# A change to a kernel

A Trainium2 kernel in raw Bass. Each change is traced through the code before it is run; then its result is given, and at the end why.

## The inputs

From the reference program:

~~~python
D_MODEL = 1024
BATCH = 1
SEQ = 256
DEPTH = 2
N_MIXERS = 2
N_CONV_LAYERS = (DEPTH + 1) // 2
N_ATTN_LAYERS = DEPTH // 2
D_FF = 2816
CONV_WIDTH = 31
DIFF_HEAD_DIM = 64
N_DIFF_HEADS = D_MODEL // (2 * DIFF_HEAD_DIM)
Q_BLOCK = 128
EPS = 1e-6
kernel_name = "hybrid_conformer_conv_diff_attn_macaron"
_drawn_inputs = setup_inputs
def setup_inputs(seed: int = 0) -> dict:
    key = jax.random.key(seed)
    ks = jax.random.split(key, 24)
    D, F, W, H, d = D_MODEL, D_FF, CONV_WIDTH, N_DIFF_HEADS, DIFF_HEAD_DIM
    NC, NA = N_CONV_LAYERS, N_ATTN_LAYERS
    nrm = lambda k, shape, s: jax.random.normal(k, shape, jnp.float32) * s
    gain = lambda k, shape: 1.0 + nrm(k, shape, 0.02)
    return {
        "x": nrm(ks[0], (BATCH, SEQ, D), 1.0),
        "ffn_norm": gain(ks[1], (DEPTH, 2, D)),
        "ffn_w_in": nrm(ks[2], (DEPTH, 2, D, 2 * F), D ** -0.5),
        "ffn_w_out": nrm(ks[3], (DEPTH, 2, F, D), F ** -0.5),
        "mix_norm": gain(ks[4], (DEPTH, D)),
        "conv_w_in": nrm(ks[5], (NC, D, 2 * D), D ** -0.5),
        "conv_b_in": nrm(ks[6], (NC, 2 * D), 0.02),
        "conv_dw": nrm(ks[7], (NC, W, D), W ** -0.5),
        "conv_dw_b": nrm(ks[8], (NC, D), 0.02),
        "conv_ln_g": gain(ks[9], (NC, D)),
        "conv_ln_b": nrm(ks[10], (NC, D), 0.02),
        "conv_w_out": nrm(ks[11], (NC, D, D), D ** -0.5),
        "conv_b_out": nrm(ks[12], (NC, D), 0.02),
        "attn_w_qkv": nrm(ks[13], (NA, D, 3 * D), D ** -0.5),
        "attn_q_norm": gain(ks[14], (NA, d)),
        "attn_k_norm": gain(ks[15], (NA, d)),
        "attn_lq1": nrm(ks[16], (NA, d), 0.1),
        "attn_lk1": nrm(ks[17], (NA, d), 0.1),
        "attn_lq2": nrm(ks[18], (NA, d), 0.1),
        "attn_lk2": nrm(ks[19], (NA, d), 0.1),
        "attn_subln_g": gain(ks[20], (NA, 2 * d)),
        "attn_w_out": nrm(ks[21], (NA, D, D), D ** -0.5),
    }
def setup_inputs(seed=0):
    import zlib
    import numpy as np
    out = dict(_drawn_inputs(seed))
    spreads = {}
    factors = {'ffn_norm': 3.373,
     'mix_norm': 2.917,
     'conv_b_in': 3.73,
     'conv_ln_g': 3.484,
     'conv_ln_b': 3.742,
     'attn_q_norm': 7.459,
     'attn_k_norm': 7.827,
     'attn_subln_g': 6.488}
    for name, (base, spread) in spreads.items():
        noise = np.random.default_rng([zlib.crc32(name.encode()), seed]).standard_normal(out[name].shape)
        drawn = base * np.exp(spread * noise) if base else spread * noise
        out[name] = __import__('jax').numpy.asarray(drawn.astype(out[name].dtype))
    for name, factor in factors.items():
        out[name] = (out[name] * factor).astype(out[name].dtype)
    return out
~~~

## The kernel

This version passes the check below. Parts that the changes do not touch are left out, as marked.

~~~python
import math
from contextlib import ExitStack
import numpy as np
import concourse.bass as bass
from concourse import mybir
ALU = mybir.AluOpType
ACT = mybir.ActivationFunctionType
F32 = mybir.dt.float32
F32R = mybir.dt.float32r
AX_X = mybir.AxisListType.X
P = 128
D = 1024
T = 256
TT = T // P
KT = D // P
F = 2816
W = 31
PAD = W - 1
H = 8
DH = 64
EPS = 1e-6
DEPTH = 2
LAMBDA_INIT = 0.8 - 0.6 * math.exp(-0.3 * 1)
HUGE = 3e38
FAR = 1e36
CH = 256
FCH = F // CH
BANK = 512
UNIT = 2048
HALF = UNIT // 2
RAW = 3
RING = 6
AHEAD = 4
MIX = 7552
VK = 3
ROWS = W + 3
PC = 64
GROUPS = (D - VK * P) // PC
SHIFTS = 16
LAG = SHIFTS - 1
HALVES = 2 * GROUPS
HALF_COLS = SHIFTS * PC
DIAG_RING = 4
STAGES = [("ffn", 0, 0, FCH), ("conv", 0, 0, 2 * D // BANK), ("ffn", 0, 1, FCH),
          ("ffn", 1, 0, FCH), ("attn", 1, 0, 3 * D // BANK), ("ffn", 1, 1, FCH)]
SECOND = {"ffn": FCH, "conv": KT // 2, "attn": KT // 2}
UNIT0, CHUNK0, OUT0, FFN0 = [], [], [], []
_u = _c = _o = _f = 0
for _kind, _, _, _chunks in STAGES:
# ... lines 50 to 57 left out
UNITS = _u
CONV, ATTN = 1, 4
POWERS = [("turn", 0, 0), ("turn", 1, 0), ("ln", 0, 0), ("turn", 2, 0), ("turn", 3, 0), ("turn", 4, 0)] \
    + [("qk", m, t) for m in range(4) for t in range(TT)] \
    + [("out", g, t) for g in range(2) for t in range(TT)] + [("turn", 5, 0)]
POWER_AT = {key: n for n, key in enumerate(POWERS)}
GROUP = 4
QKV_CHUNKS = [0, 2, 4, 1, 3, 5]
Q_OR_K = [0, 1, 3, 4]
STEPS = H * TT
EARLY = 4
TAPS_DONE = [VK * W - EARLY - 2, VK * W - EARLY - 1, VK * W]
def trunk(nc, x, ffn_norm, mix_norm, conv_b_in, conv_b_out,
          attn_q_norm, attn_k_norm, attn_lq1, attn_lk1, attn_lq2, attn_lk2, attn_subln_g,
          shape_consts, conv_table, conv_diags, units, out):
    with ExitStack() as ctx:
        def sb(name, shape, dt=F32):
            return ctx.enter_context(nc.sbuf_tensor(name, shape, dt))
        def sem(name):
            return ctx.enter_context(nc.semaphore(name))
        raw = [sb(f"raw{i}", [P, UNIT]) for i in range(RAW)]
        w_hi = [sb(f"w_hi{i}", [P, UNIT], F32R) for i in range(RING)]
        w_lo = [sb(f"w_lo{i}", [P, UNIT], F32R) for i in range(RING)]
        xs = sb("xs", [P, TT, D])
        xg = sb("xg", [P, TT, D])
        gain = sb("gain", [P, 2, D])
        a_hi = sb("a_hi", [P, KT, T], F32R)
        a_lo = sb("a_lo", [P, KT, T], F32R)
        h_hi = sb("h_hi", [P, 2, 2, T], F32R)
        h_lo = sb("h_lo", [P, 2, 2, T], F32R)
        hs = sb("hs", [P, 2, TT, CH])
        hid, sil = hs[:, 0, :, :], hs[:, 1, :, :]
        consts = sb("consts", [P, P + 2 * P])
        ident = consts[:, 0:P]
        dist = consts[:, P:3 * P]
        ss = sb("ss", [P, 6, TT, 2])
        rstd = sb("rstd", [P, 6, TT])
        msq = sb("msq", [P, 6, TT])
# ... lines 96 to 99 left out
        acc = ctx.enter_context(nc.psum_tensor("acc", [P, 4, BANK], F32))
        pg = ctx.enter_context(nc.psum_tensor("pg", [P, 2, BANK], F32))
        pt = ctx.enter_context(nc.psum_tensor("pt", [P, 2, BANK], F32))
# ... lines 103 to 110 left out
        cv = mix[:, at:at + KT * T].rearrange("p (k n) -> p k n", k=KT)
# ... lines 112 to 127 left out
        at += 1
        assert at <= MIX
        b_in = xg
        at = 0
        qT = mix[:, at:at + H * T].rearrange("p (h n) -> p h n", h=H)
        at += H * T
        kT = mix[:, at:at + H * T].rearrange("p (h n) -> p h n", h=H)
# ... lines 135 to 159 left out
        raw_ready = [sem(f"raw_ready{i}") for i in range(RAW)]
        hi_done = sem("hi_done")
        lo_done = sem("lo_done")
        unit_begun = sem("unit_begun")
        x_loaded = [sem(f"x_loaded{t}") for t in range(TT)]
        consts_loaded = sem("consts_loaded")
        gain0_loaded = sem("gain0_loaded")
        gain_loaded = [sem("gain_loaded0"), sem("gain_loaded1")]
        x_ready = sem("x_ready")
        xg_ready = sem("xg_ready")
        turned = sem("turned")
        a_hi_done = sem("a_hi_done")
        a_lo_done = sem("a_lo_done")
# ... lines 173 to 178 left out
        chunk_out = sem("chunk_out")
        hid_turned = sem("hid_turned")
        h_hi_done = sem("h_hi_done")
# ... lines 182 to 225 left out
        block = ctx.enter_context(nc.Block())
        def sums(g):
            return acc[:, 2 + g % 2, 0:P]
        def by_parity(j):
            return (pg, pt)[j // 2][:, j % 2, :].rearrange("p (i n) -> p i n", i=2)
        @block.sync
        def _(sp):
            def load(n):
                if n >= RAW:
                    sp.wait_ge(lo_done, 2 * (n - RAW + 1))
                sp.dma_start(raw[n % RAW][:, :], units[n]).then_inc(raw_ready[n % RAW], 16)
            for t in range(TT):
                sp.dma_start(xs[:, t, :], x[0, t * P:(t + 1) * P, :]).then_inc(x_loaded[t], 16)
            for n in range(UNITS):
                load(n)
            for half in range(2):
                for t in range(TT):
                    sp.wait_ge(x_ready, 4 * 5 + 2 * half + t + 1)
                    sp.dma_start(out[0, t * P:(t + 1) * P, half * BANK:(half + 1) * BANK],
                                 xs[:, t, half * BANK:(half + 1) * BANK]).then_inc(out_stored, 16)
            sp.wait_ge(out_stored, 16 * 4)
        @block.gpsimd
        def _(pool):
            gains = [ffn_norm[0, 0], mix_norm[0], ffn_norm[0, 1], ffn_norm[1, 0], mix_norm[1], ffn_norm[1, 1]]
            def load_gain(n):
                pool.dma_start(gain[:, n % 2, :], gains[n].partition_broadcast(P)).then_inc(gain_loaded[n % 2], 16)
# ... lines 252 to 259 left out
            for n, (kind, a, t) in enumerate(POWERS):
# ... lines 261 to 268 left out
                pool.wait_ge(mean_done, n + 1)
                nc.gpsimd.tensor_tensor(dst, src, exponent[:, 0:src.shape[-1]], ALU.pow).then_inc(power_done, 1)
                if kind == "turn" and a == 0:
                    pool.wait_ge(hi_done, 2 * 8)
                    load_gain(1)
                    pool.dma_start(table, conv_table).then_inc(table_loaded, 16)
                    pool.dma_start(b_out, conv_b_out[0].partition_broadcast(P)).then_inc(b_out_loaded, 16)
                if kind == "turn" and a < 4:
                    pool.wait_ge(xg_ready, 4 * (a + 1))
                    load_gain(a + 2)
                if kind == "turn" and a == 0:
                    for h in range(DIAG_RING):
# ... lines 281 to 295 left out
        def _(pe):
            def unit_ready(n, i=0):
                pe.wait_ge(lo_done, 2 * (n + 1) + i * 2 * RING)
# ... lines 299 to 307 left out
                    if ends is not None:
                        mm.then_inc(ends, 1)
            def first_unit(n, part, banks, hooks={}, i=0, norm=None):
                if n:
                    unit_ready(n, i)
                else:
                    pe.wait_ge(lo_done, 1)
                hi, lo = w_hi[n % RING], w_lo[n % RING]
                pieces = [(k, t) for k in range(4) for t in range(TT)]
                if norm is not None:
                    pieces.sort(key=lambda piece: piece[1])
                for j, (k, t) in enumerate(pieces):
                    if j in hooks:
                        hooks[j]()
                    if norm is not None and k == 0:
                        pe.wait_ge(a_lo_done, 4 * norm + 2 * part + t + 1)
                    if n == 0 and j == 2:
                        unit_ready(n)
                    kt = 4 * part + k
                    cols = slice(k * BANK, (k + 1) * BANK)
                    tok = slice(t * P, (t + 1) * P)
                    end = kt == KT - 1
                    products([banks[t]], a_hi[:, kt, tok], a_lo[:, kt, tok], [(hi[:, cols], lo[:, cols])],
                             kt == 0, end, j == 0, chunk_done if end else None)
            def second_unit(s, n, left, first, last, hooks={}, i=0, by_tile=False):
                unit_ready(n, i)
                hi, lo = w_hi[n % RING], w_lo[n % RING]
                def part(k, t, halves, end, begins):
                    s_hi, s_lo = left(k)
                    tok = slice(t * P, (t + 1) * P)
                    moves = [(hi[:, k * D + h * BANK:k * D + (h + 1) * BANK],
                              lo[:, k * D + h * BANK:k * D + (h + 1) * BANK]) for h in halves]
                    products([acc[:, 2 * t + h, :] for h in halves], s_hi[:, tok], s_lo[:, tok], moves,
                             first and k == 0, end, begins, acc_done if end else None)
                if last:
                    for h in range(2):
                        for t in range(TT):
                            if h == t == 1 and s + 1 < len(STAGES):
                                turn(s + 1, 0, 0)
                            for k in range(2):
                                part(k, t, (h,), k == 1, h == t == k == 0)
                else:
                    pieces = [(k, t) for k in range(2) for t in range(TT)]
                    if by_tile:
                        pieces.sort(key=lambda piece: piece[1])
                    for j, (k, t) in enumerate(pieces):
                        if j in hooks:
                            hooks[j]()
                        part(k, t, (0, 1), False, j == 0)
            def turn(r, half, t):
                pe.wait_ge(xg_ready, 4 * r + 2 * half + t + 1)
                if half:
                    pe.wait_ge(a_lo_done, 4 * r + t + 1)
                for k in range(4):
                    mm = pe.transpose(pt[:, t, k * P:(k + 1) * P],
                                      xg[:, t, half * BANK + k * P:half * BANK + (k + 1) * P], ident)
                mm.then_inc(turned, 1)
            def enter(s, banks):
                turn(s, 0, 1)
                first_unit(UNIT0[s], 0, banks, {5: lambda: turn(s, 1, 0), 6: lambda: turn(s, 1, 1)}, norm=s)
                first_unit(UNIT0[s] + 1, 1, banks, norm=s)
            def ffn(s):
                f, u, o0 = FFN0[s], UNIT0[s], OUT0[s]
                banks = [pg[:, t, :] for t in range(TT)]
                banks0 = [acc[:, 2 * t, :] for t in range(TT)]
                def turn_hidden(c, i=0):
                    pe.wait_ge(chunk_out, 2 * (o0 + c + 1) + i * 4)
                    for k in range(2):
                        for t in range(TT):
                            mm = pe.transpose(pt[:, 0, (2 * k + t) * P:(2 * k + t + 1) * P],
                                              hid[:, t, k * P:(k + 1) * P], ident)
                    mm.then_inc(hid_turned, 1)
                def hidden_ready(c, i=0):
                    pe.wait_ge(h_lo_done, FCH * f + c + 1 + i * 2)
                def left(slot):
                    return lambda k: (h_hi[:, slot, k, :], h_lo[:, slot, k, :])
                enter(s, banks0)
                def chunk(c, b, i, first):
                    if c > 1:
                        pe.wait_ge(chunk_out, 2 * (o0 + c) + i * 4)
                    n = u + 2 + 3 * (c - 1)
                    first_unit(n, 0, banks, {4: lambda: turn_hidden(c - 1, 0)} if first else {}, i)
                    first_unit(n + 1, 1, banks, {}, i)
                    hidden_ready(c - 1, i)
                    second_unit(s, n + 2, left((c - 1) % 2), first, False, {2: lambda: turn_hidden(c, i)}, i)
                chunk(1, 1, 0, True)
                chunk(2, 0, 0, False)
                with pe.Fori(0, (FCH - 3) // 2) as i:
                    chunk(3, 1, i, False)
                    chunk(4, 0, i, False)
                hidden_ready(FCH - 1)
                second_unit(s, u + 32, left((FCH - 1) % 2), False, True)
            def a_left(w):
                return lambda k: (a_hi[:, 2 * w + k, :], a_lo[:, 2 * w + k, :])
# ... lines 402 to 478 left out
            def attn(s):
# ... lines 480 to 580 left out
                second_unit(s, u + 14, a_left(2), False, False,
                            {1: lambda: turn_o(1, 1), 2: lambda: pe.wait_ge(o_lo_done, 4)}, by_tile=True)
                second_unit(s, u + 15, a_left(3), False, True)
            pe.wait_ge(consts_loaded, 16)
            turn(0, 0, 0)
            for s, (kind, _, _, _) in enumerate(STAGES):
                {"ffn": ffn, "conv": conv, "attn": attn}[kind](s)
        @block.scalar
        def _(act):
            def round_half(n, half, i=0):
                if half == 0:
                    act.wait_ge(raw_ready[n % RAW], 16 * (n // RAW + 1) + i * (16 * RING // RAW))
                    if n >= RING:
                        act.wait_ge(unit_begun, n - RING + 2 + i * RING)
                cols = slice(half * HALF, (half + 1) * HALF)
                nc.scalar.copy(w_hi[n % RING][:, cols], raw[n % RAW][:, cols]).then_inc(hi_done, 1)
            def tick(n, i=0, mid=None):
                if n + AHEAD < UNITS:
                    round_half(n + AHEAD, 0, i)
                if mid is not None:
                    mid()
                if n + AHEAD < UNITS:
                    round_half(n + AHEAD, 1, i)
            def turn(r, half, t):
                act.wait_ge(turned, 4 * r + 2 * half + t + 1)
                nc.scalar.copy(a_hi[:, 4 * half:4 * half + 4, t * P:(t + 1) * P],
                               pt[:, t, :].rearrange("p (k n) -> p k n", k=4)).then_inc(a_hi_done, 1)
            def square(r, half, t):
                if r == 0:
                    act.wait_ge(x_loaded[t], 16)
                else:
                    act.wait_ge(x_ready, 4 * (r - 1) + 2 * half + t + 1)
                if 4 * r + 2 * half + t >= 2:
                    act.wait_ge(ss_done, 4 * r + 2 * half + t - 1)
                nc.scalar.activation(junk[:, t, :], xs[:, t, half * BANK:(half + 1) * BANK], ACT.Square,
                                     accum_out=ss[:, r, t, half:half + 1]).then_inc(ss_done, 1)
            def enter(s):
                n = UNIT0[s] + AHEAD
                for half in range(2):
                    for t in range(TT):
                        turn(s, half, t)
                    for t in range(TT):
                        square(s, half, t)
                    round_half(n, half)
            def ffn(s):
                f, u, c0 = FFN0[s], UNIT0[s], CHUNK0[s]
                def gate(c, i=0):
                    for t in range(TT):
                        act.wait_ge(chunk_done, 2 * (c0 + c) + t + 1 + i * 4)
                        src = pg[:, t, 0:CH] if c else acc[:, 2 * t, 0:CH]
                        nc.scalar.activation(sil[:, t, :], src, ACT.Silu,
                                             scale=rstd[:, s, t:t + 1]).then_inc(silu_done, 1)
                def hidden(c, i=0):
                    act.wait_ge(hid_turned, FCH * f + c + 1 + i * 2)
                    nc.scalar.copy(h_hi[:, c % 2, :, :].rearrange("p k n -> p (k n)"), pt[:, 0, :]).then_inc(h_hi_done, 1)
                if s == 0:
                    for half in range(2):
                        for t in range(TT):
                            square(s, half, t)
                    for t in range(TT):
                        turn(s, 0, t)
                    for n in range(3):
                        round_half(n, 0)
                        round_half(n, 1)
                    for t in range(TT):
                        turn(s, 1, t)
                    round_half(3, 0)
                    round_half(3, 1)
                    tick(u)
                else:
                    enter(s)
                if s:
                    tick(u + 1)
                act.wait_ge(power_done, POWER_AT["turn", s, 0] + 1)
                gate(0)
                if s == 0:
                    tick(u + 1)
                tick(u + 2, 0, lambda: hidden(0))
                def chunk(c, i, skip_first):
                    n = u + 2 + 3 * (c - 1)
                    if not skip_first:
                        tick(n, i)
                    tick(n + 1, i)
                    gate(c, i)
                    tick(n + 2, i, lambda: hidden(c, i))
                chunk(1, 0, True)
                chunk(2, 0, False)
                peel = s == len(STAGES) - 1
                with act.Fori(0, (FCH - 3) // 2 - peel) as i:
                    chunk(3, i, False)
                    chunk(4, i, False)
                if peel:
                    chunk(FCH - 2, 0, False)
                    chunk(FCH - 1, 0, False)
                tick(u + 32)
            def conv(s):
                u, c0 = UNIT0[s], CHUNK0[s]
# ... lines 678 to 731 left out
            def attn(s):
# ... lines 733 to 757 left out
                def set_bias(h):
                    if h >= 2:
                        act.wait_ge(mx_done, 2 * h - 2)
                    nc.scalar.activation(bias[:, h % 2, :], dist, ACT.Copy, scale=-2.0 ** (-8.0 * (h + 1) / H)).then_inc(bias_set, 1)
# ... lines 762 to 797 left out
                tick(u + 1)
                act.wait_ge(lam_sum, 1)
                nc.scalar.activation(lsum, lsum, ACT.Exp).then_inc(lam_exp, 1)
                set_bias(0)
                set_bias(1)
                tick(u + 2)
                act.wait_ge(power_done, POWER_AT["turn", s, 0] + 1)
                take(0)
                tick(u + 3)
# ... lines 807 to 861 left out
                round_o(1, 1)
                tick(u + 14)
                tick(u + 15)
            act.dma_start(gain[:, 0, :], ffn_norm[0, 0].partition_broadcast(P)).then_inc(gain0_loaded, 16)
            act.dma_start(consts[:, :], shape_consts).then_inc(consts_loaded, 16)
            for s, (kind, _, _, _) in enumerate(STAGES):
                {"ffn": ffn, "conv": conv, "attn": attn}[kind](s)
        @block.vector
        def _(dve):
# ... lines 871 to 875 left out
            def power_ready(*key):
                dve.wait_ge(power_done, POWER_AT[key] + 1)
            def rest_half(n, half, i=0):
                dve.wait_ge(hi_done, 2 * n + half + 1 + i * 2 * RING)
                cols = slice(half * HALF, (half + 1) * HALF)
                nc.vector.tensor_tensor(w_lo[n % RING][:, cols], raw[n % RAW][:, cols],
                                        w_hi[n % RING][:, cols].bitcast(F32), ALU.subtract).then_inc(lo_done, 1)
            def tick(n, i=0, mid=None):
                if n + AHEAD < UNITS:
                    rest_half(n + AHEAD, 0, i)
                if mid is not None:
                    mid()
                if n + AHEAD < UNITS:
                    rest_half(n + AHEAD, 1, i)
            def update(r, half, t, scale):
                cols = slice(half * BANK, (half + 1) * BANK)
                dve.wait_ge(acc_done, 4 * (r - 1) + 2 * half + t + 1)
                nc.vector.scalar_tensor_tensor(out=xs[:, t, cols], in0=acc[:, 2 * t + half, :], scalar=scale,
                                               in1=xs[:, t, cols], op0=ALU.mult, op1=ALU.add).then_inc(x_ready, 1)
            def times_gain(r, half, t):
                cols = slice(half * BANK, (half + 1) * BANK)
                if r:
                    dve.wait_ge(x_ready, 4 * (r - 1) + 2 * half + t + 1)
                    dve.wait_ge(gain_loaded[r % 2], 16 * ((r + 1) // 2))
                else:
                    dve.wait_ge(x_loaded[t], 16)
                    dve.wait_ge(gain0_loaded, 16)
                nc.vector.tensor_tensor(xg[:, t, cols], xs[:, t, cols], gain[:, r % 2, cols], ALU.mult).then_inc(xg_ready, 1)
            def turn_rest(r, half, t):
                dve.wait_ge(a_hi_done, 4 * r + 2 * half + t + 1)
                dst = (slice(None), slice(4 * half, 4 * half + 4), slice(t * P, (t + 1) * P))
                nc.vector.tensor_tensor(a_lo[dst], pt[:, t, :].rearrange("p (k n) -> p k n", k=4),
                                        a_hi[dst].bitcast(F32), ALU.subtract).then_inc(a_lo_done, 1)
            def token_factors(r):
                dve.wait_ge(ss_done, 4 * (r + 1))
                link(nc.vector.tensor_tensor(msq[:, r, :], ss[:, r, :, 0], ss[:, r, :, 1], ALU.add))
                nc.vector.tensor_scalar(msq[:, r, :], msq[:, r, :], 1.0 / D, EPS, ALU.mult, ALU.add).then_inc(mean_done, 1)
            def enter(s, scale):
                if s == 0:
                    for half in range(2):
                        for t in range(TT):
                            times_gain(s, half, t)
                    for t in range(TT):
                        turn_rest(s, 0, t)
                    for n in range(3):
                        rest_half(n, 0)
                        rest_half(n, 1)
                    for t in range(TT):
                        turn_rest(s, 1, t)
                    token_factors(s)
                    rest_half(3, 0)
                    rest_half(3, 1)
# ... lines 928 to 940 left out
                token_factors(s)
                rest_half(n, 1)
            def ffn(s):
                f, u, c0 = FFN0[s], UNIT0[s], CHUNK0[s]
                def gated(c, i=0):
                    for t in range(TT):
                        dve.wait_ge(silu_done, 2 * (FCH * f + c) + t + 1 + i * 4)
                        src = pg[:, t, CH:2 * CH] if c else acc[:, 2 * t, CH:2 * CH]
                        nc.vector.scalar_tensor_tensor(out=hid[:, t, :], in0=src,
                                                       scalar=rstd[:, s, t:t + 1], in1=sil[:, t, :],
                                                       op0=ALU.mult, op1=ALU.mult).then_inc(chunk_out, 1)
                def hidden(c, i=0):
                    dve.wait_ge(h_hi_done, FCH * f + c + 1 + i * 2)
                    nc.vector.tensor_tensor(h_lo[:, c % 2, :, :].rearrange("p k n -> p (k n)"), pt[:, 0, :],
                                            h_hi[:, c % 2, :, :].rearrange("p k n -> p (k n)").bitcast(F32),
                                            ALU.subtract).then_inc(h_lo_done, 1)
                if s:
                    tick(u + 1)
                power_ready("turn", s, 0)
                gated(0)
                if s == 0:
                    tick(u + 1)
                tick(u + 2, 0, lambda: hidden(0))
                def chunk(c, i, skip_first):
                    n = u + 2 + 3 * (c - 1)
                    if not skip_first:
                        tick(n, i)
                    tick(n + 1, i)
                    gated(c, i)
                    tick(n + 2, i, lambda: hidden(c, i))
                chunk(1, 0, True)
                chunk(2, 0, False)
                peel = s == len(STAGES) - 1
                with dve.Fori(0, (FCH - 3) // 2 - peel) as i:
                    chunk(3, i, False)
                    chunk(4, i, False)
                if peel:
                    chunk(FCH - 2, 0, False)
                    chunk(FCH - 1, 0, False)
                tick(u + 32)
            def conv(s):
                u, c0 = UNIT0[s], CHUNK0[s]
# ... lines 983 to 1185 left out
NAMES = ["x", "ffn_norm", "mix_norm", "conv_b_in", "conv_b_out", "attn_q_norm", "attn_k_norm", "attn_lq1",
# ... lines 1187 to 1195 left out
    for s, (kind, layer, which, chunks) in enumerate(STAGES):
# ... lines 1197 to 1220 left out
def kernel(**inputs):
# ... lines 1222 to 1224 left out
    arrays, args = {}, []
    for name in NAMES:
        a = np.ascontiguousarray(inputs[name])
        arrays[f"in_{name}"] = a
        args.append(nc.dram_tensor(f"in_{name}", a.shape, mybir.dt.from_np(a.dtype), kind="ExternalInput").ap())
    away = np.arange(P)[:, None] + P - np.arange(2 * P)[None, :]
    consts = np.concatenate([np.eye(P), np.where(away < 0, FAR, away)], axis=1).astype(np.float32)
    arrays["in_consts"] = consts
    args.append(nc.dram_tensor("in_consts", consts.shape, F32, kind="ExternalInput").ap())
    table, spread = conv_layouts(*(np.asarray(inputs[n])[0] for n in ("conv_dw", "conv_dw_b", "conv_ln_g", "conv_ln_b")))
    for name, a in (("in_conv_table", table), ("in_conv_diags", spread)):
        arrays[name] = a
        args.append(nc.dram_tensor(name, a.shape, mybir.dt.from_np(a.dtype), kind="ExternalInput").ap())
# ... lines 1238 to 1240 left out
    args.append(nc.dram_tensor("in_units", a.shape, F32, kind="ExternalInput").ap())
    y = nc.dram_tensor("out_y", (1, T, D), F32, kind="ExternalOutput").ap()
# ... lines 1243 to 1245 left out
~~~

## The check

Each version is built for the chip and then run in the instruction-level simulator with its race detector on. The run must end, and the outputs must be finite and agree with the reference within bounds. A version can fail by a data race, a semaphore race, a deadlock, NaN or inf, wrong values, a read of memory that it has not written, or a refusal by the build. The simulator fills memory that was never written with NaN and refuses most reads of bytes that still belong to an earlier tile.

## Change 1, to the kernel above

~~~diff
--- before.py
+++ after.py
@@ -31,6 +31,8 @@
 RAW = 3
 RING = 6
 AHEAD = 4
+PIECED = 2
+WARM = (7, 4)
 MIX = 7552
 VK = 3
 ROWS = W + 3
@@ -69,7 +71,7 @@
 TAPS_DONE = [VK * W - EARLY - 2, VK * W - EARLY - 1, VK * W]
 def trunk(nc, x, ffn_norm, mix_norm, conv_b_in, conv_b_out,
           attn_q_norm, attn_k_norm, attn_lq1, attn_lk1, attn_lq2, attn_lk2, attn_subln_g,
-          shape_consts, conv_table, conv_diags, units, out):
+          shape_first, shape_dist, conv_table, conv_diags, units, out):
     with ExitStack() as ctx:
         def sb(name, shape, dt=F32):
             return ctx.enter_context(nc.sbuf_tensor(name, shape, dt))
@@ -87,9 +89,10 @@
         h_lo = sb("h_lo", [P, 2, 2, T], F32R)
         hs = sb("hs", [P, 2, TT, CH])
         hid, sil = hs[:, 0, :, :], hs[:, 1, :, :]
-        consts = sb("consts", [P, P + 2 * P])
-        ident = consts[:, 0:P]
-        dist = consts[:, P:3 * P]
+        first = sb("first", [P, P + KT])
+        ident = first[:, 0:P]
+        gain0 = first[:, P:P + KT]
+        dist = sb("dist", [P, 2 * P])[:, :]
         ss = sb("ss", [P, 6, TT, 2])
         rstd = sb("rstd", [P, 6, TT])
         msq = sb("msq", [P, 6, TT])
@@ -128,6 +131,7 @@
         at += 1
         assert at <= MIX
         b_in = xg
+        hT = cv[:, 0:2, :]
         at = 0
         qT = mix[:, at:at + H * T].rearrange("p (h n) -> p h n", h=H)
         at += H * T
@@ -161,9 +165,15 @@
         hi_done = sem("hi_done")
         lo_done = sem("lo_done")
         unit_begun = sem("unit_begun")
-        x_loaded = [sem(f"x_loaded{t}") for t in range(TT)]
-        consts_loaded = sem("consts_loaded")
-        gain0_loaded = sem("gain0_loaded")
+        x_loaded = [[sem(f"x_loaded{half}{t}") for t in range(TT)] for half in range(2)]
+        first_loaded = sem("first_loaded")
+        dist_loaded = sem("dist_loaded")
+        warm_set = sem("warm_set")
+        quarter_ready = [[sem(f"quarter_ready{n}{k}") for k in range(4)] for n in range(PIECED)]
+        even_hi_done = sem("even_hi_done")
+        even_lo_done = sem("even_lo_done")
+        tile_hi_done = sem("tile_hi_done")
+        tile_lo_done = sem("tile_lo_done")
         gain_loaded = [sem("gain_loaded0"), sem("gain_loaded1")]
         x_ready = sem("x_ready")
         xg_ready = sem("xg_ready")
@@ -234,9 +244,23 @@
                 if n >= RAW:
                     sp.wait_ge(lo_done, 2 * (n - RAW + 1))
                 sp.dma_start(raw[n % RAW][:, :], units[n]).then_inc(raw_ready[n % RAW], 16)
-            for t in range(TT):
-                sp.dma_start(xs[:, t, :], x[0, t * P:(t + 1) * P, :]).then_inc(x_loaded[t], 16)
-            for n in range(UNITS):
+            def load_quarter(n, k):
+                cols = slice(k * BANK, (k + 1) * BANK)
+                sp.dma_start(raw[n][:, cols], units[n][:, cols]).then_inc(quarter_ready[n][k], 16)
+            def load_x(half, t):
+                cols = slice(half * BANK, (half + 1) * BANK)
+                sp.dma_start(xs[:, t, cols], x[0, t * P:(t + 1) * P, cols]).then_inc(x_loaded[half][t], 16)
+            load_x(0, 0)
+            load_quarter(0, 0)
+            load_quarter(0, 1)
+            load_x(0, 1)
+            load_quarter(0, 2)
+            load_quarter(0, 3)
+            load_x(1, 0)
+            load_x(1, 1)
+            for k in range(4):
+                load_quarter(1, k)
+            for n in range(PIECED, UNITS):
                 load(n)
             for half in range(2):
                 for t in range(TT):
@@ -271,10 +295,12 @@
                 if kind == "turn" and a == 0:
                     pool.wait_ge(hi_done, 2 * 8)
                     load_gain(1)
+                    pool.dma_start(dist[:, :], shape_dist).then_inc(dist_loaded, 16)
                     pool.dma_start(table, conv_table).then_inc(table_loaded, 16)
                     pool.dma_start(b_out, conv_b_out[0].partition_broadcast(P)).then_inc(b_out_loaded, 16)
                 if kind == "turn" and a < 4:
-                    pool.wait_ge(xg_ready, 4 * (a + 1))
+                    if a:
+                        pool.wait_ge(xg_ready, 4 * a)
                     load_gain(a + 2)
                 if kind == "turn" and a == 0:
                     for h in range(DIAG_RING):
@@ -308,21 +334,30 @@
                     if ends is not None:
                         mm.then_inc(ends, 1)
             def first_unit(n, part, banks, hooks={}, i=0, norm=None):
-                if n:
+                early = norm == 0
+                if n >= 4:
                     unit_ready(n, i)
-                else:
-                    pe.wait_ge(lo_done, 1)
                 hi, lo = w_hi[n % RING], w_lo[n % RING]
                 pieces = [(k, t) for k in range(4) for t in range(TT)]
-                if norm is not None:
+                if early:
+                    pieces.sort(key=lambda piece: (piece[0] // 2, piece[1]))
+                elif norm is not None:
                     pieces.sort(key=lambda piece: piece[1])
                 for j, (k, t) in enumerate(pieces):
                     if j in hooks:
                         hooks[j]()
-                    if norm is not None and k == 0:
+                    if early:
+                        block = 2 * part + t
+                        if k == 3:
+                            pe.wait_ge(a_lo_done, block + 1)
+                        else:
+                            pe.wait_ge(tile_lo_done, 3 * block + k + 1)
+                    elif norm is not None and k == 0:
                         pe.wait_ge(a_lo_done, 4 * norm + 2 * part + t + 1)
-                    if n == 0 and j == 2:
-                        unit_ready(n)
+                    if early and k % 2 == 0:
+                        pe.wait_ge(even_lo_done, 2 * n + k // 2 + 1)
+                    elif n < 4:
+                        pe.wait_ge(lo_done, 2 * n + k // 2 + 1)
                     kt = 4 * part + k
                     cols = slice(k * BANK, (k + 1) * BANK)
                     tok = slice(t * P, (t + 1) * P)
@@ -355,14 +390,26 @@
                             hooks[j]()
                         part(k, t, (0, 1), False, j == 0)
             def turn(r, half, t):
-                pe.wait_ge(xg_ready, 4 * r + 2 * half + t + 1)
+                if r:
+                    pe.wait_ge(xg_ready, 4 * (r - 1) + 2 * half + t + 1)
+                else:
+                    pe.wait_ge(x_loaded[half][t], 16)
                 if half:
                     pe.wait_ge(a_lo_done, 4 * r + t + 1)
                 for k in range(4):
                     mm = pe.transpose(pt[:, t, k * P:(k + 1) * P],
-                                      xg[:, t, half * BANK + k * P:half * BANK + (k + 1) * P], ident)
+                                      (xg if r else xs)[:, t, half * BANK + k * P:half * BANK + (k + 1) * P], ident)
                 mm.then_inc(turned, 1)
+            def warm_up(count):
+                for _ in range(count):
+                    pe.matmul(pg[:, 0, :], h_hi[:, 0, 0, 0:P], h_hi[:, 0, :, :].rearrange("p k n -> p (k n)"),
+                              start=True, stop=True)
             def enter(s, banks):
+                if s == 0:
+                    first_unit(0, 0, banks, {2: lambda: turn(0, 0, 1), 4: lambda: turn(0, 1, 0)}, norm=0)
+                    turn(0, 1, 1)
+                    first_unit(1, 1, banks, norm=0)
+                    return
                 turn(s, 0, 1)
                 first_unit(UNIT0[s], 0, banks, {5: lambda: turn(s, 1, 0), 6: lambda: turn(s, 1, 1)}, norm=s)
                 first_unit(UNIT0[s] + 1, 1, banks, norm=s)
@@ -370,8 +417,9 @@
                 f, u, o0 = FFN0[s], UNIT0[s], OUT0[s]
                 banks = [pg[:, t, :] for t in range(TT)]
                 banks0 = [acc[:, 2 * t, :] for t in range(TT)]
-                def turn_hidden(c, i=0):
-                    pe.wait_ge(chunk_out, 2 * (o0 + c + 1) + i * 4)
+                def turn_last():
+                    c = FCH - 1
+                    pe.wait_ge(chunk_out, 2 * (o0 + c + 1))
                     for k in range(2):
                         for t in range(TT):
                             mm = pe.transpose(pt[:, 0, (2 * k + t) * P:(2 * k + t + 1) * P],
@@ -382,19 +430,21 @@
                 def left(slot):
                     return lambda k: (h_hi[:, slot, k, :], h_lo[:, slot, k, :])
                 enter(s, banks0)
-                def chunk(c, b, i, first):
+                def chunk(c, i, first, last=False):
                     if c > 1:
                         pe.wait_ge(chunk_out, 2 * (o0 + c) + i * 4)
                     n = u + 2 + 3 * (c - 1)
-                    first_unit(n, 0, banks, {4: lambda: turn_hidden(c - 1, 0)} if first else {}, i)
+                    first_unit(n, 0, banks, {}, i)
                     first_unit(n + 1, 1, banks, {}, i)
                     hidden_ready(c - 1, i)
-                    second_unit(s, n + 2, left((c - 1) % 2), first, False, {2: lambda: turn_hidden(c, i)}, i)
-                chunk(1, 1, 0, True)
-                chunk(2, 0, 0, False)
-                with pe.Fori(0, (FCH - 3) // 2) as i:
-                    chunk(3, 1, i, False)
-                    chunk(4, 0, i, False)
+                    second_unit(s, n + 2, left((c - 1) % 2), first, False, {2: turn_last} if last else {}, i)
+                chunk(1, 0, True)
+                chunk(2, 0, False)
+                with pe.Fori(0, (FCH - 3) // 2 - 1) as i:
+                    chunk(3, i, False)
+                    chunk(4, i, False)
+                chunk(FCH - 2, 0, False)
+                chunk(FCH - 1, 0, False, True)
                 hidden_ready(FCH - 1)
                 second_unit(s, u + 32, left((FCH - 1) % 2), False, True)
             def a_left(w):
@@ -581,15 +631,18 @@
                 second_unit(s, u + 14, a_left(2), False, False,
                             {1: lambda: turn_o(1, 1), 2: lambda: pe.wait_ge(o_lo_done, 4)}, by_tile=True)
                 second_unit(s, u + 15, a_left(3), False, True)
-            pe.wait_ge(consts_loaded, 16)
+            pe.wait_ge(warm_set, 1)
+            warm_up(WARM[0])
+            pe.wait_ge(first_loaded, 16)
             turn(0, 0, 0)
+            warm_up(WARM[1])
             for s, (kind, _, _, _) in enumerate(STAGES):
                 {"ffn": ffn, "conv": conv, "attn": attn}[kind](s)
         @block.scalar
         def _(act):
             def round_half(n, half, i=0):
                 if half == 0:
-                    act.wait_ge(raw_ready[n % RAW], 16 * (n // RAW + 1) + i * (16 * RING // RAW))
+                    act.wait_ge(raw_ready[n % RAW], 16 * (n // RAW + (n % RAW >= PIECED)) + i * (16 * RING // RAW))
                     if n >= RING:
                         act.wait_ge(unit_begun, n - RING + 2 + i * RING)
                 cols = slice(half * HALF, (half + 1) * HALF)
@@ -607,7 +660,7 @@
                                pt[:, t, :].rearrange("p (k n) -> p k n", k=4)).then_inc(a_hi_done, 1)
             def square(r, half, t):
                 if r == 0:
-                    act.wait_ge(x_loaded[t], 16)
+                    act.wait_ge(x_loaded[half][t], 16)
                 else:
                     act.wait_ge(x_ready, 4 * (r - 1) + 2 * half + t + 1)
                 if 4 * r + 2 * half + t >= 2:
@@ -630,20 +683,41 @@
                         src = pg[:, t, 0:CH] if c else acc[:, 2 * t, 0:CH]
                         nc.scalar.activation(sil[:, t, :], src, ACT.Silu,
                                              scale=rstd[:, s, t:t + 1]).then_inc(silu_done, 1)
-                def hidden(c, i=0):
+                def hidden(c, i=0, last=False):
                     act.wait_ge(hid_turned, FCH * f + c + 1 + i * 2)
-                    nc.scalar.copy(h_hi[:, c % 2, :, :].rearrange("p k n -> p (k n)"), pt[:, 0, :]).then_inc(h_hi_done, 1)
+                    nc.scalar.copy(h_hi[:, c % 2, :, :].rearrange("p k n -> p (k n)"),
+                                   pt[:, 0, :] if last else hT.rearrange("p k n -> p (k n)")).then_inc(h_hi_done, 1)
                 if s == 0:
+                    def tile(half, t, k):
+                        act.wait_ge(turned, 2 * half + t + 1)
+                        kt = 4 * half + k
+                        nc.scalar.activation(a_hi[:, kt, t * P:(t + 1) * P], pt[:, t, k * P:(k + 1) * P], ACT.Copy,
+                                             scale=gain0[:, kt:kt + 1]).then_inc(a_hi_done if k == 3 else tile_hi_done, 1)
+                    def quarter(n, k):
+                        act.wait_ge(quarter_ready[n][k], 16)
+                        cols = slice(k * BANK, (k + 1) * BANK)
+                        nc.scalar.copy(w_hi[n][:, cols], raw[n][:, cols]).then_inc(hi_done if k % 2 else even_hi_done, 1)
+                    act.wait_ge(first_loaded, 16)
+                    tile(0, 0, 0)
+                    quarter(0, 0)
+                    tile(0, 0, 1)
+                    quarter(0, 1)
+                    tile(0, 0, 2)
+                    tile(0, 0, 3)
+                    for k in range(4):
+                        tile(0, 1, k)
+                    quarter(0, 2)
+                    quarter(0, 3)
+                    for t in range(TT):
+                        for k in range(4):
+                            tile(1, t, k)
+                    for k in range(4):
+                        quarter(1, k)
+                    round_half(2, 0)
+                    round_half(2, 1)
                     for half in range(2):
                         for t in range(TT):
                             square(s, half, t)
-                    for t in range(TT):
-                        turn(s, 0, t)
-                    for n in range(3):
-                        round_half(n, 0)
-                        round_half(n, 1)
-                    for t in range(TT):
-                        turn(s, 1, t)
                     round_half(3, 0)
                     round_half(3, 1)
                     tick(u)
@@ -656,22 +730,20 @@
                 if s == 0:
                     tick(u + 1)
                 tick(u + 2, 0, lambda: hidden(0))
-                def chunk(c, i, skip_first):
+                def chunk(c, i, skip_first, last=False):
                     n = u + 2 + 3 * (c - 1)
                     if not skip_first:
                         tick(n, i)
                     tick(n + 1, i)
                     gate(c, i)
-                    tick(n + 2, i, lambda: hidden(c, i))
+                    tick(n + 2, i, lambda: hidden(c, i, last))
                 chunk(1, 0, True)
                 chunk(2, 0, False)
-                peel = s == len(STAGES) - 1
-                with act.Fori(0, (FCH - 3) // 2 - peel) as i:
+                with act.Fori(0, (FCH - 3) // 2 - 1) as i:
                     chunk(3, i, False)
                     chunk(4, i, False)
-                if peel:
-                    chunk(FCH - 2, 0, False)
-                    chunk(FCH - 1, 0, False)
+                chunk(FCH - 2, 0, False)
+                chunk(FCH - 1, 0, False, True)
                 tick(u + 32)
             def conv(s):
                 u, c0 = UNIT0[s], CHUNK0[s]
@@ -798,6 +870,7 @@
                 tick(u + 1)
                 act.wait_ge(lam_sum, 1)
                 nc.scalar.activation(lsum, lsum, ACT.Exp).then_inc(lam_exp, 1)
+                act.wait_ge(dist_loaded, 16)
                 set_bias(0)
                 set_bias(1)
                 tick(u + 2)
@@ -862,8 +935,7 @@
                 round_o(1, 1)
                 tick(u + 14)
                 tick(u + 15)
-            act.dma_start(gain[:, 0, :], ffn_norm[0, 0].partition_broadcast(P)).then_inc(gain0_loaded, 16)
-            act.dma_start(consts[:, :], shape_consts).then_inc(consts_loaded, 16)
+            act.dma_start(first[:, :], shape_first).then_inc(first_loaded, 16)
             for s, (kind, _, _, _) in enumerate(STAGES):
                 {"ffn": ffn, "conv": conv, "attn": attn}[kind](s)
         @block.vector
@@ -894,12 +966,8 @@
                                                in1=xs[:, t, cols], op0=ALU.mult, op1=ALU.add).then_inc(x_ready, 1)
             def times_gain(r, half, t):
                 cols = slice(half * BANK, (half + 1) * BANK)
-                if r:
-                    dve.wait_ge(x_ready, 4 * (r - 1) + 2 * half + t + 1)
-                    dve.wait_ge(gain_loaded[r % 2], 16 * ((r + 1) // 2))
-                else:
-                    dve.wait_ge(x_loaded[t], 16)
-                    dve.wait_ge(gain0_loaded, 16)
+                dve.wait_ge(x_ready, 4 * (r - 1) + 2 * half + t + 1)
+                dve.wait_ge(gain_loaded[r % 2], 16 * ((r + 1) // 2))
                 nc.vector.tensor_tensor(xg[:, t, cols], xs[:, t, cols], gain[:, r % 2, cols], ALU.mult).then_inc(xg_ready, 1)
             def turn_rest(r, half, t):
                 dve.wait_ge(a_hi_done, 4 * r + 2 * half + t + 1)
@@ -912,16 +980,44 @@
                 nc.vector.tensor_scalar(msq[:, r, :], msq[:, r, :], 1.0 / D, EPS, ALU.mult, ALU.add).then_inc(mean_done, 1)
             def enter(s, scale):
                 if s == 0:
-                    for half in range(2):
-                        for t in range(TT):
-                            times_gain(s, half, t)
+                    def tile(half, t, k):
+                        block, kt = 2 * half + t, 4 * half + k
+                        if k == 3:
+                            dve.wait_ge(a_hi_done, block + 1)
+                        else:
+                            dve.wait_ge(tile_hi_done, 3 * block + k + 1)
+                        tok = slice(t * P, (t + 1) * P)
+                        nc.vector.scalar_tensor_tensor(out=a_lo[:, kt, tok], in0=pt[:, t, k * P:(k + 1) * P],
+                                                       scalar=gain0[:, kt:kt + 1], in1=a_hi[:, kt, tok].bitcast(F32),
+                                                       op0=ALU.mult, op1=ALU.subtract) \
+                            .then_inc(a_lo_done if k == 3 else tile_lo_done, 1)
+                    def quarter(n, k):
+                        if k % 2:
+                            dve.wait_ge(hi_done, 2 * n + k // 2 + 1)
+                        else:
+                            dve.wait_ge(even_hi_done, 2 * n + k // 2 + 1)
+                        cols = slice(k * BANK, (k + 1) * BANK)
+                        nc.vector.tensor_tensor(w_lo[n][:, cols], raw[n][:, cols], w_hi[n][:, cols].bitcast(F32),
+                                                ALU.subtract).then_inc(lo_done if k % 2 else even_lo_done, 1)
+                    nc.vector.memset(h_hi[:, 0, :, :].bitcast(F32), 1.0).then_inc(warm_set, 1)
+                    dve.wait_ge(first_loaded, 16)
+                    tile(0, 0, 0)
+                    quarter(0, 0)
+                    tile(0, 0, 1)
+                    quarter(0, 1)
+                    tile(0, 0, 2)
+                    tile(0, 0, 3)
+                    for k in range(4):
+                        tile(0, 1, k)
+                    quarter(0, 2)
+                    quarter(0, 3)
                     for t in range(TT):
-                        turn_rest(s, 0, t)
-                    for n in range(3):
-                        rest_half(n, 0)
-                        rest_half(n, 1)
-                    for t in range(TT):
-                        turn_rest(s, 1, t)
+                        for k in range(4):
+                            tile(1, t, k)
+                    for k in range(4):
+                        quarter(1, k)
+                    rest_half(2, 0)
+                    rest_half(2, 1)
                     token_factors(s)
                     rest_half(3, 0)
                     rest_half(3, 1)
@@ -941,7 +1037,7 @@
                 token_factors(s)
                 rest_half(n, 1)
             def ffn(s):
-                f, u, c0 = FFN0[s], UNIT0[s], CHUNK0[s]
+                f, u, c0, o0 = FFN0[s], UNIT0[s], CHUNK0[s], OUT0[s]
                 def gated(c, i=0):
                     for t in range(TT):
                         dve.wait_ge(silu_done, 2 * (FCH * f + c) + t + 1 + i * 4)
@@ -949,34 +1045,44 @@
                         nc.vector.scalar_tensor_tensor(out=hid[:, t, :], in0=src,
                                                        scalar=rstd[:, s, t:t + 1], in1=sil[:, t, :],
                                                        op0=ALU.mult, op1=ALU.mult).then_inc(chunk_out, 1)
-                def hidden(c, i=0):
+                def turn_hidden(c, i=0):
+                    dve.wait_ge(chunk_out, 2 * (o0 + c + 1) + i * 4)
+                    for a in range(4):
+                        for b in range(4):
+                            mm = nc.vector.transpose(
+                                hT[b * 32:(b + 1) * 32, :, :].rearrange("p k (t n) -> p k t n", t=TT)[:, :, :, a * 32:(a + 1) * 32],
+                                hid[a * 32:(a + 1) * 32, :, :].rearrange("p t (k n) -> p k t n", k=2)[:, :, :, b * 32:(b + 1) * 32])
+                    mm.then_inc(hid_turned, 1)
+                def hidden(c, i=0, last=False):
                     dve.wait_ge(h_hi_done, FCH * f + c + 1 + i * 2)
-                    nc.vector.tensor_tensor(h_lo[:, c % 2, :, :].rearrange("p k n -> p (k n)"), pt[:, 0, :],
+                    nc.vector.tensor_tensor(h_lo[:, c % 2, :, :].rearrange("p k n -> p (k n)"),
+                                            pt[:, 0, :] if last else hT.rearrange("p k n -> p (k n)"),
                                             h_hi[:, c % 2, :, :].rearrange("p k n -> p (k n)").bitcast(F32),
                                             ALU.subtract).then_inc(h_lo_done, 1)
                 if s:
                     tick(u + 1)
                 power_ready("turn", s, 0)
                 gated(0)
+                turn_hidden(0)
                 if s == 0:
                     tick(u + 1)
                 tick(u + 2, 0, lambda: hidden(0))
-                def chunk(c, i, skip_first):
+                def chunk(c, i, skip_first, last=False):
                     n = u + 2 + 3 * (c - 1)
                     if not skip_first:
                         tick(n, i)
                     tick(n + 1, i)
                     gated(c, i)
-                    tick(n + 2, i, lambda: hidden(c, i))
+                    if not last:
+                        turn_hidden(c, i)
+                    tick(n + 2, i, lambda: hidden(c, i, last))
                 chunk(1, 0, True)
                 chunk(2, 0, False)
-                peel = s == len(STAGES) - 1
-                with dve.Fori(0, (FCH - 3) // 2 - peel) as i:
+                with dve.Fori(0, (FCH - 3) // 2 - 1) as i:
                     chunk(3, i, False)
                     chunk(4, i, False)
-                if peel:
-                    chunk(FCH - 2, 0, False)
-                    chunk(FCH - 1, 0, False)
+                chunk(FCH - 2, 0, False)
+                chunk(FCH - 1, 0, False, True)
                 tick(u + 32)
             def conv(s):
                 u, c0 = UNIT0[s], CHUNK0[s]
@@ -1228,9 +1334,11 @@
         arrays[f"in_{name}"] = a
         args.append(nc.dram_tensor(f"in_{name}", a.shape, mybir.dt.from_np(a.dtype), kind="ExternalInput").ap())
     away = np.arange(P)[:, None] + P - np.arange(2 * P)[None, :]
-    consts = np.concatenate([np.eye(P), np.where(away < 0, FAR, away)], axis=1).astype(np.float32)
-    arrays["in_consts"] = consts
-    args.append(nc.dram_tensor("in_consts", consts.shape, F32, kind="ExternalInput").ap())
+    gain0 = np.asarray(inputs["ffn_norm"])[0, 0].reshape(KT, P).T
+    first = np.ascontiguousarray(np.concatenate([np.eye(P, dtype=np.float32), gain0], axis=1))
+    for name, a in (("in_first", first), ("in_dist", np.where(away < 0, FAR, away).astype(np.float32))):
+        arrays[name] = a
+        args.append(nc.dram_tensor(name, a.shape, F32, kind="ExternalInput").ap())
     table, spread = conv_layouts(*(np.asarray(inputs[n])[0] for n in ("conv_dw", "conv_dw_b", "conv_ln_g", "conv_ln_b")))
     for name, a in (("in_conv_table", table), ("in_conv_diags", spread)):
         arrays[name] = a
~~~

### Trace

1. Hunks in order.
- Constants `PIECED = 2`, `WARM = (7, 4)`.
- `consts` splits into `first` (`ident`, `gain0`) and `dist`; `hT = cv[:, 0:2, :]` aliases `mix`.
- New semaphores: `x_loaded[half][t]`, `first_loaded`, `dist_loaded`, `warm_set`, `quarter_ready`, `even_hi/lo_done`, `tile_hi/lo_done`.
- Sync: x in four pieces, units 0 and 1 in quarters.
- Pool: loads `dist`; `xg_ready` wait becomes `4 * a`, skipped for a = 0.
- PE `first_unit`: per-piece waits for n < 4; `turn` reads `xs` for r = 0; `warm_up` writes `pg[:, 0, :]` from `h_hi`; `enter(0)` has new hooks; only the last chunk is transposed on PE.
- ACT: `raw_ready` count; per-k `tile` reads of `pt`; `quarter`; `hidden` reads `hT`; peeled loop; `dist_loaded` wait.
- DVE: `times_gain` without r = 0; per-k `tile`; `quarter`; memset; `turn_hidden` by 32×32 transposes.
- Host: `in_first`, `in_dist`.

2. Can the build stop on a new operand? The memset writes `h_hi[:, 0, :, :].bitcast(F32)`, an SBUF 4-byte view. `warm_up` has a stationary of 128 columns and a moving of 2·256 = 512 columns, one bank, `start=True`. The matmul reads as float32r bytes that were written through an F32 view; the Trainium skill does not say whether the build objects, so this stays open. The DVE transposes take 32 partitions from `a * 32` and write 32 from `b * 32`, free shape [2, 2, 32] on both sides, one SBUF input each. The Trainium skill, VectorE page, gives the DVE transpose as 32×32 blocks, which these are. DVE `tile` has one PSUM tensor input, `pt`, and an SBUF pointer scalar. No printed operand shows a certain refusal.

3. Name clash: `first` is the SBUF tensor in `trunk`, and `chunk(c, i, first, ...)` and `second_unit` take a parameter of that name inside the PE function only. `act.dma_start(first[:, :], ...)` sees the tensor. `block = 2 * part + t` is local to `first_unit`. Neither disturbs anything.

4. Start of the run. DVE memsets `h_hi[:, 0]` and raises `warm_set` to 1; PE waits on it before seven warm matmuls. PE then waits `first_loaded >= 16` for `ident`, and `turn(0, 0, 0)` waits `x_loaded[0][0] >= 16`. Four transposes fill `pt[:, 0, 0:512]`. `pt` is `[P, 2, BANK]` fp32, so `pt[:, 0, :]` is 512 × 4 = 2048 bytes per partition, exactly one bank, on all 128 partitions. `turned` becomes 1. Each first read here has its writer and its wait.

5. Who read that bank in the passing version? ACT `turn` copied all of `pt[:, t, :]` in one instruction and raised `a_hi_done`. DVE `turn_rest` waited `a_hi_done >= 4 * r + 2 * half + t + 1` and then read the whole bank. ACT's read had completed before DVE's started, so the two engines never held the bank together.

6. The new version splits each read in four. Block (half 0, t 0):
- ACT `tile(0, 0, 0)` waits `turned >= 1`, reads `pt[:, 0, 0:128]`, raises `tile_hi_done` to 1.
- DVE `tile(0, 0, 0)` waits `tile_hi_done >= 3 * 0 + 0 + 1 = 1`, reads `pt[:, 0, 0:128]`.
- ACT `quarter(0, 0)` waits `quarter_ready[0][0]` only. ACT `tile(0, 0, 1)` waits `turned >= 1`, already met, and reads `pt[:, 0, 128:256]`.

Does anything order DVE's read of columns 0:128 against ACT's read of columns 128:256? ACT's waits in this stretch are `turned`, `quarter_ready` and `first_loaded`. None is raised by DVE; `tile_lo_done` is waited on by PE alone. DVE's `tile(0, 0, 0)` waits for ACT's k = 0 only, so it is not after ACT's k = 1. The pair is unordered, in the same bank and all four quadrants.

7. Are two reads at different columns a conflict? The Trainium skill, PSUM page, states that any two of TensorE, ScalarE and VectorE on one bank × quadrant at once raise a collision, read against read included, and whether the columns are the same or disjoint. So the pair in step 6 is a bank conflict that nothing orders.

8. The loop repeats it. For block (0, 1), ACT issues `tile(0, 1, k)`, k = 0..3, back to back on `pt[:, 1, :]`. DVE `tile(0, 1, 0)` waits `tile_hi_done >= 4` and is released just as ACT goes on to columns 128:256 of the same bank; k = 1 waits for 5 while ACT reads 256:384. Here the overlap is the natural schedule. Blocks 2 and 3 have thresholds 7, 8, 9 and 10, 11, 12 with the same shape. Only k = 3, waiting on `a_hi_done >= block + 1`, follows all of ACT's reads.

9. PE's rewrites of `pt`. `turn(0, 1, 0)` at hook 4 waits `a_lo_done >= 1`, raised by DVE `tile(0, 0, 3)`, the last DVE read of bank 0, itself after ACT's k = 3. `turn(0, 1, 1)` waits `a_lo_done >= 2`. Both overwrites are covered by those lines.

10. Deadlock in `enter(0)`? Piece order is (0,0), (1,0), (0,1), (1,1), (2,0), (3,0), (2,1), (3,1). Pieces 0 and 1 need `tile_lo_done` 1, 2, `even_lo_done` 1, `lo_done` 1, all made before any t = 1 work. Hook 2 issues `turn(0, 0, 1)`; piece 2 needs `tile_lo_done >= 4`, reached after DVE finishes block 0. Piece 4 needs `even_lo_done >= 2` from `quarter(0, 2)`, which follows block 1. Unit 1 needs `tile_lo_done` 7 to 12 and `even_lo_done` 3, 4; `turn(0, 1, 1)` is issued before it. No cycle forms.

11. Counts. `hi_done` and `lo_done` still gain 2 per unit (k = 1, 3). `raw_ready`: n = 2 needs 16·(0+1) = 16; n = 3 needs 16·(1+0) = 16, the first whole load of slot 0; n = 5 needs 32. `load(3)` waits `lo_done >= 2`, from `quarter(0, 3)`, the last DVE read of `raw[0]`. `xg_ready` loses four increments; `turn` and pool shift by 4. The left-out lines of conv and attn are not judged.

12. Hidden path. `hid_turned` per stage: 10 from DVE and 1 from PE, total 11 = FCH. The loop runs (11−3)//2−1 = 3 trips, chunks 3 to 8, then 9 and 10. PE's `turn_last` waits for `chunk_out` of chunk 10, after DVE's `turn_hidden(9)` in DVE order. `turn_hidden(c)` rewrites `hT` after DVE `hidden(c−1)`, which waited on `h_hi_done` for ACT's read. No semaphore wait stands between DVE's own read of `hT` and that rewrite, nor between the transposes' read of `hid` and the next `gated`; these same-engine pairs come later than step 6. The other users of `mix` are left out.

13. Weighing. The counts and waits close, and no refusal is certain, though the float32r warm-up operand and the 4-D transposes leave a small chance of one. The first fault in the run is the unordered ScalarE and VectorE reads of `pt[:, 0, :]` in `tile`, present on every schedule since no wait joins them. The forecast is a PSUM bank conflict reported as a data race in the first block of stage 0.

Verdict before the run: it fails with a data race (chance of passing: 12 in 100).

### Result

The version failed with a data race.

~~~text
PsumBankConflict: PSUM bank conflict (core 0): DVE READ(pt) and the earlier Activation READ(pt) both use PSUM bank 6, partitions 0-31, and nothing orders them: the earlier instruction is Activation instruction #7 and engine DVE is only synchronized with Activation instructions through #2.
Prior Instruction I-4308 : ACT Activation wait:S[turned]>=1 out=[dt.float32r@a_hi_set+768:[[2048, 128], [1, 128]]] in=[dt.float32@pt_set+384:[[1024, 128], [1, 128]], 0, dt.float32@first_set+131:[[136, 128], [1, 1]], 0] func=ActivationFunctionType.Copy  update:S[a_hi_done]++1
Current Instruction I-5549 : DVE TensorScalarPtr wait:S[tile_hi_done]>=1 out=[dt.float32r@a_lo_set:[[2048, 128], [1, 128]]] in=[dt.float32@pt_set:[[1024, 128], [1, 128]], dt.float32@first_set+128:[[136, 128], [1, 1]], dt.float32@a_hi_set:[[2048, 128], [1, 128]]] op0=AluOpType.mult reverse0=False op1=AluOpType.subtract reverse1=False apply_transpose=False is_tensor_scalar_addr=False is_scalar_tensor_tensor=True is_tensor_tensor_scan=False negate_second_output=False  update:S[tile_lo_done]++1
~~~

## Trying a fix

Step 6 found this. Here I-5549 is DVE `tile(0, 0, 0)` and I-4308, Activation #7, is ACT's k = 3, at `pt_set+384`. `tile_hi_done>=1` covers Activation through #2 only. Every DVE `tile` read must wait for its block's k = 3 read.

~~~diff
--- before.py
+++ after.py
@@ -983,8 +983,5 @@
                     def tile(half, t, k):
                         block, kt = 2 * half + t, 4 * half + k
-                        if k == 3:
-                            dve.wait_ge(a_hi_done, block + 1)
-                        else:
-                            dve.wait_ge(tile_hi_done, 3 * block + k + 1)
+                        dve.wait_ge(a_hi_done, block + 1)
                         tok = slice(t * P, (t + 1) * P)
                         nc.vector.scalar_tensor_tensor(out=a_lo[:, kt, tok], in0=pt[:, t, k * P:(k + 1) * P],
~~~

With `a_hi_done >= block + 1` before all four DVE reads, ACT has left the bank; its next reads there follow PE's rewrite, which waits on `a_lo_done`. ACT waits for no DVE count inside a block, so no cycle forms. `tile_hi_done` keeps its increments without a waiter, which disturbs no count. The remaining risk is a hidden fault: `hT` over `mix`, or the DVE transposes. Passing is more likely than not. Chance of passing: 73 in 100.

The patched version passed the check.

The run confirms the order within each block; the patched version was not run on a chip. The patch cures the fault and gives up overlapping DVE's first three tiles with ACT's later ones; `tile_hi_done` could now go. "Every DVE `tile` read must wait" is too strong: separate banks would serve. "PE's rewrite, which waits on `a_lo_done`" holds after blocks 0 and 1; `turn_last` and `turn(1, 0, 1)` wait on `chunk_out` and `xg_ready`.

## Why change 1 failed

The deciding rule is the one that step 7 takes from the PSUM page: two engines on one bank × quadrant at once collide, read against read and at disjoint columns included. In the passing kernel ACT read the whole bank in one copy, and `turn_rest` waited on `a_hi_done` before reading. A chip would be harmed too when the reads overlap: that page reports a collision error and wrong read data.

The trace in hindsight. Steps 6 and 7 decided it: the right bank, DVE instruction and rule. Step 6 paired DVE's k = 0 read with ACT's k = 1; the message names k = 3, equally unordered. Step 8's repeat in blocks 1 to 3 goes with the same line, since the wait in the patched version counts `block + 1` for each k. One sentence of step 12 is false: semaphore waits do stand between the same-engine pairs on `hT` and `hid`. `turn_hidden(c)` waits on `chunk_out` for `gated(c)`, which DVE issues after the read of `hT` in `hidden(c−1)`. Before the next `gated`, DVE's `hidden(c)` waits on `h_hi_done`, which ACT raises only after its wait on `hid_turned` from the last transpose. These lines stand unchanged in the patched version. The run got past the build, which settles the doubts of steps 2 and 13 on the float32r warm-up operand and the 4-D transposes. Steps 11 and 12 left the left-out lines of conv and attn and the other users of `mix` unjudged.

To carry over. When accesses of two engines to one PSUM bank, reads included, are split into pieces with a wait per piece, check that every access of one engine is ordered against every access of the other in the same bank and 32-partition quadrant, by a wait on either side, or that the pieces lie in different banks or quadrants.
